# A change to a kernel

A Trainium2 kernel in raw Bass. Each change is traced through the code before it is run; then its result is given, and at the end why.

## The inputs

From the reference program:

~~~python
D_MODEL = 1024
BATCH = 1
SEQ = 512
DEPTH = 2
DEC_BATCH = 8
DEC_SEQ = 8
PAST_LEN = 256
PAGE_SIZE = 128
SSD_HEADS = 6
SSD_HEAD_DIM = 64
SSD_INNER = SSD_HEADS * SSD_HEAD_DIM
SSD_GROUPS = 2
SSD_STATE = 128
SSD_CONV = 4
SSD_CONV_DIM = SSD_INNER + 2 * SSD_GROUPS * SSD_STATE
SSD_CHUNK = 64
GLA_HEADS = 4
GLA_HEAD_K = 32
GLA_HEAD_V = 64
GLA_DK = GLA_HEADS * GLA_HEAD_K
GLA_DV = GLA_HEADS * GLA_HEAD_V
GLA_GATE_RANK = 16
GLA_TAU = 16.0
GLA_CHUNK = 16
ATT_HEADS = 6
ATT_HEAD_DIM = 64
ATT_DIM = ATT_HEADS * ATT_HEAD_DIM
DILATION_PATTERNS = ((128, 1), (512, 4), (2048, 16))
ATT_MAX_WINDOW = 2048
ATT_KEYS = DILATION_PATTERNS[0][0] // DILATION_PATTERNS[0][1] + 1
ATT_Q_BLOCK = 64
D_MIX = SSD_INNER + GLA_DV + ATT_DIM
IN_SPLITS = (SSD_INNER, SSD_CONV_DIM, SSD_HEADS,
             GLA_DK, GLA_DK, GLA_DV, GLA_DV, GLA_GATE_RANK,
             ATT_DIM, ATT_DIM, ATT_DIM)
D_IN_PROJ = sum(IN_SPLITS)
D_FF = ((8 * D_MODEL // 3 + 127) // 128) * 128
~~~

The reference program's inputs, by name, type and shape:

~~~text
x_prompt: float32 [1, 512, 1024]
x_sample: float32 [8, 8, 1024]
c_prompt: float32 [1, 1024]
c_sample: float32 [8, 1024]
state_ssd: float32 [2, 8, 6, 64, 128]
state_ssd_conv: float32 [2, 8, 3, 896]
state_gla: float32 [2, 8, 4, 32, 64]
cache_attn_k: float32 [2, 8, 256, 6, 64]
cache_attn_v: float32 [2, 8, 256, 6, 64]
w_in: float32 [2, 1024, 3222]
w_out: float32 [2, 1024, 1024]
ssd_conv_w: float32 [2, 4, 896]
ssd_conv_b: float32 [2, 896]
ssd_dt_bias: float32 [2, 6]
ssd_a_log: float32 [2, 6]
ssd_d: float32 [2, 6]
ssd_norm_w: float32 [2, 384]
gla_w_gate: float32 [2, 16, 128]
gla_b_gate: float32 [2, 128]
gla_norm_w: float32 [2, 64]
norm_w: float32 [2, 3, 1024]
w_mod: float32 [2, 1024, 9216]
b_mod: float32 [2, 9216]
ffn1_w_in: float32 [2, 1024, 5632]
ffn1_w_out: float32 [2, 2816, 1024]
ffn2_w_in: float32 [2, 1024, 5632]
ffn2_w_out: float32 [2, 2816, 1024]
norm_f: float32 [1024]
~~~

## The kernel

This version passes the check below. Parts that the changes do not touch are left out, as marked.

~~~python
import math
from contextlib import ExitStack
import concourse.bass as bass
from concourse import mybir
F32 = mybir.dt.float32
F32R = mybir.dt.float32r
I32 = mybir.dt.int32
ALU = mybir.AluOpType
ACT = mybir.ActivationFunctionType
AX = mybir.AxisListType
D = 1024
DEPTH = 2
SEQ = 512
NB, NI = 8, 8
TS = NB * NI
T = SEQ + TS
HALF = T // 2
P = 128
# ... lines 19 to 32 left out
AH, AD = 6, 64
AI = AH * AD
NJ = AH * AD // P
NCH = SEQ // P
NTT = NCH + 1
NEG = -1e30
splits = (SI, CT * P, SH, GH * GK, GH * GK, GDV, GDV, RANK, AI, AI, AI)
# ... lines 40 to 64 left out
def projection_groups():
    out = []
    for u, (kind, c0, width) in enumerate(IN_UNITS):
        nth = sum(1 for k, _, _ in IN_UNITS[:u] if k == kind)
        if kind in ("av", "gv"):
            out += [(u, kind, "token", t, nth) for t in range(NTT)]
# ... lines 71 to 88 left out
def program(nc, A, O):
    ctx = ExitStack()
    with ctx:
# ... lines 92 to 98 left out
        def sem(name):
            if name not in stage_sems:
                stage_sems[name] = stage_ctx.enter_context(nc.semaphore(name))
            return stage_sems[name]
# ... lines 103 to 123 left out
        tri8 = sb("tri8", [TS, TS])
# ... lines 125 to 130 left out
        PS = ctx.enter_context(nc.psum_tensor("PS", [P, 8, 512], F32))
        MASKS = (("levm", 8 * P), ("nwin", SEQ), ("ndec", PAST + TS), ("rmask", T), ("hmask", GDV), ("bd64", P), ("gts", P),
                 ("tri", P))
# ... lines 134 to 140 left out
        nwin, ndec, rmask, hmask, bd64, gts, tri = [mask(n) for n, _ in MASKS[1:]]
# ... lines 142 to 174 left out
        IN_W = DT * T + (CT * (T + CONV - 1) + CT * NB * (NI + CONV - 1) + CT * (CONV - 1 + NB * (CONV - 1))) \
            + 2 * T + NJ * T + NTT * AI + T + NTT * GDV + 2 * (DT * T + P - TS)
# ... lines 177 to 198 left out
        def unit_kind(n):
# ... lines 200 to 205 left out
            half, r = divmod(m, HF + DT)
# ... lines 207 to 217 left out
        def load_unit(e, n, i=0):
# ... lines 219 to 223 left out
            dst = slot_view(wslot, n).rearrange("p (k n) -> p k n", n=w)
            if kind[0] == "up":
                v = dram_rows(A[f"ffn{kind[1]}_w_in"], l).rearrange("p k (g n) -> p k g n", g=2)
                for g in range(2):
                    e.dma_start(dst[:, g * DT:(g + 1) * DT], v[:, :, g, bass.ds((kind[2] * HF + kind[3] + 2 * i) * P, P)])\
# ... lines 229 to 233 left out
            elif kind[0] == "in" and IN_UNITS[kind[1]][0] == "lr":
                for a, b, c0 in ((0, DT_AT, O_LR), (DT_AT, w, O_DT)):
                    e.dma_start(dst[:, :, a:b], dram_rows(A["w_in"], l)[:, :, c0:c0 + b - a]).then_inc(w_ready[n % 2], 16)
# ... lines 237 to 241 left out
            for a, b in ((0, cut), (cut, k)):
                e.dma_start(dst[:, a:b], v[:, k0 + a:k0 + b, bass.ds(c0, w)]).then_inc(w_ready[n % 2], 16)
# ... lines 244 to 288 left out
        def load_mod(e, l, dst, t, k0, k1):
            return e.dma_start(dst, dram_rows(A["w_mod"], l)[:, k0:k1, bass.ds(t * P, MW)])
# ... lines 291 to 351 left out
        with ExitStack() as st:
            N_SETUP_MODS = 2 * DT // MODC + 1
            xin, wm, xsq, cin, nfr, prow = scoped(
                st, "setup", [(NTT, D), (4, DT * MW), (DT, T), (1, D), (1, P), (2 * DEPTH, P)])
            own(st, "opening_weights", [P, X_BASE + 3 * XW + 2 * SLOT - NTT * D - 4 * DT * MW - DT * T - D - P - 2 * DEPTH * P])
# ... lines 357 to 383 left out
            def _(e):
# ... lines 385 to 397 left out
                link(e.affine_select(out=tri[:], in_=ones[:], compare_op=ALU.is_ge, fill=0.0,
# ... lines 399 to 412 left out
            def _(e):
# ... lines 414 to 418 left out
                for lay in range(DEPTH):
                    rows, crow = prow[:, 2 * lay, :], prow[:, 2 * lay + 1, :]
                    def load(dst, src):
                        e.dma_start(dst, src).then_inc(sem("params_loaded"), 16)
# ... lines 423 to 446 left out
            def _(e):
# ... lines 448 to 453 left out
                e.wait_ge(s_in, 16 * NTT)
# ... lines 455 to 494 left out
            def _(e):
# ... lines 496 to 513 left out
                for k in range(7):
# ... lines 515 to 517 left out
                    link(e.tensor_tensor(levm[:, 1 + k, :], t0, tri[:], ALU.mult))
                link(e.tensor_tensor(levm[:, 1, :], levm[:, 1, :], ident[:], ALU.add))
                link(e.tensor_scalar(t0, xf, float(NI), None, ALU.is_lt))
                link(e.tensor_tensor(tri8[:], tri[0:TS, 0:TS], t0[0:TS, 0:TS], ALU.mult))
# ... lines 522 to 641 left out
        def tail_dve(e, q, m, banks, first_done, second_done, opening, before=lambda: None):
# ... lines 643 to 674 left out
        def ffn_block(l, q, k, m_gate, n0, next_units, pending):
# ... lines 676 to 678 left out
            if True:
# ... lines 680 to 757 left out
                with nc.Block(no_gpsimd_drain=True) as block:
# ... lines 759 to 946 left out
                    def _(e):
# ... lines 948 to 961 left out
                        def copy(g, m, dst, bank, done):
# ... lines 963 to 965 left out
                            e.activation(dst, PS[:, bank, 0:HALF], ACT.Copy).then_inc(snap, 1)
# ... lines 967 to 1332 left out
        for l in range(DEPTH):
# ... lines 1334 to 1348 left out
            (dt_x, dt_abs, dt_pos, dt_one, dt_ln, dt_eq, dt_, a_) = [tiny[:, i, 0:NTT * SH] for i in range(8)]
            bias6, alog6, dcol, te = tiny[:, 8, 0:SH], tiny[:, 9, 0:SH], tiny[:, 10, 0:NJ], tiny[:, 11, 0:SH]
            dec, decN, d6 = tiny[:, 11, 8:8 + 2 * SH], tiny[:, 12, 0:NJ * NB], tiny[:, 13, 0:SH]
# ... lines 1352 to 1355 left out
            akT, av = scoped(att_in, "att_in", [(NJ, T), (NTT, AI)])
            gla_in2 = gla_in.enter_context(ExitStack())
            glr, gv = scoped(gla_in2, "gla_in", [(1, T), (NTT, GDV)])
# ... lines 1359 to 1391 left out
            W, kEt, wg = carve(mix_t, [(GH, SEQ), (NTT, P), (1, P)])
# ... lines 1393 to 1417 left out
            group_of_tile = {g[4] - NJ: n for n, g in enumerate(groups) if g[1] == "zx"}
            ATT_FROM = last_group[max(u for u, x in enumerate(IN_UNITS) if x[0] in ("aqk", "av"))] + 1
            CONV_ORDER = [g[4] - NJ for g in groups if g[1] == "zx" and g[4] >= NJ]
            CIN_AT = 6
            def conv_of(s):
                i, odd = divmod(s - CIN_AT - 2, 2)
# ... lines 1424 to 1427 left out
            def group_at(s):
                n, part = divmod(s - DENSE_LAG, 2)
                return (ATT_FROM + n, part) if n >= 0 and ATT_FROM + n < NG else (None, 0)
            with nc.Block(no_gpsimd_drain=True) as block:
                @block.sync
                def _(e):
                    for dst, name in ((bias6, "ssd_dt_bias"), (alog6, "ssd_a_log"), (d6, "ssd_d")):
                        e.dma_start(dst, A[name][bass.ds(l, 1)].to_broadcast([P, SH])).then_inc(sem("ssd_params"), 16)
# ... lines 1436 to 1441 left out
                    for n in range(u_in + 2, u_out + 2):
                        if n == u_in + 4:
                            clear_retired(e)
                        if n == u_in + 11:
# ... lines 1446 to 1455 left out
                            for t in range(NTT):
                                for m in range(ATT_FROM - 2 * NTT + t, ATT_FROM, NTT):
                                    e.wait_ge(kept_by[m], kept_no[m])
                                if t < NCH:
                                    dst = O["v_p"][bass.ds(l, 1), 0, t * P:(t + 1) * P].rearrange("a t h d -> (a t) (h d)")
                                else:
                                    dst = O["v_s"][bass.ds(l, 1)].rearrange("a b i h d -> (a b i) (h d)")
                                e.dma_start(dst, av[0:P if t < NCH else TS, t, :]).then_inc(sem("v_stored"), 16)
                        load_unit(e, n)
                    e.wait_ge(sem("gla_stored"), 16 * 2 * GH)
                    e.wait_ge(sem("v_stored"), 16 * NTT)
# ... lines 1467 to 1477 left out
                def _(e):
# ... lines 1479 to 1498 left out
                    def gate_in():
# ... lines 1500 to 1506 left out
                        for c in range(NTT):
                            nt = P if c < NCH else TS
                            ins = e.matmul(PS[0:nt, 6, c * SH:(c + 1) * SH], glr[DT_AT:DT_AT + SH, c * P:c * P + nt],
# ... lines 1510 to 1564 left out
                    def gla_sample_out():
# ... lines 1566 to 1572 left out
                        for h in range(GH):
                            p2, h2 = divmod(h, 2)
# ... lines 1575 to 1599 left out
                    def scores(u):
                        h, i = divmod(u, NCH)
# ... lines 1602 to 1614 left out
                    def values(u):
                        h, i = divmod(u, NCH)
# ... lines 1617 to 1680 left out
                def keep(e, n, on_scalar):
# ... lines 1682 to 1684 left out
                    def move(dst, src, f=None, scale=1.0):
                        if on_scalar:
                            return e.activation(dst, src, ACT.Copy if f is None else f, scale=scale)
                        if scale != 1.0:
                            return e.tensor_scalar(dst, src, scale, None, ALU.mult)
                        return e.tensor_copy(dst, src)
                    nt = P if c < NCH else TS
                    if kind == "aqk":
                        ins = move(halves((aqT if m < NJ else akT)[:, m % NJ, :]), bank2(b))
# ... lines 1694 to 1703 left out
                    elif kind in ("av", "gv"):
                        width = IN_UNITS[u][2]
                        dst = av[0:nt, c, m * width:(m + 1) * width] if kind == "av" else gv[0:nt, c, :]
                        ins = move(dst, PS[0:nt, b, 0:width])
# ... lines 1708 to 1718 left out
                def _(e):
# ... lines 1720 to 1739 left out
                    def o_copy(u):
                        h, i = divmod(u, NCH)
# ... lines 1742 to 1824 left out
                def _(e):
# ... lines 1826 to 1906 left out
                    def dt_out():
# ... lines 1908 to 1920 left out
                        e.scalar_tensor_tensor(out=by_head(a_), in0=by_head(dt_), scalar=-1.0, in1=bc(alog6, 1, NTT),
# ... lines 1922 to 2082 left out
                        if s in (1, 4):
                            gla_norm(s // 4)
                        if s == CIN_AT:
                            e.wait_ge(sem("gla_stored"), 16 * 2 * GH)
                            e.wait_ge(sem("cin_turned"), 1)
                            e.tensor_copy(Us[:, :, :, 0:CONV - 1],
                                          PS[:, 7, 0:CT * NC3].rearrange("p (c b r) -> p c b r", c=CT, b=NB))\
                                .then_inc(sem("cin_kept"), 1)
                        if conv_of(s) is not None:
                            taps(conv_of(s))
            scope.close()
            gla_in2.close()
            end_stage()
            scope = ExitStack()
            ring, qbd, KT, Sd, PTd, ktok, rows = scoped(
                scope, "dec", [(4, 2, AI), (NJ, 2, P), (2, NJ, PAST), (NJ, PAST + TS), (NJ, 3 * P), (2, AI), (1, CT * P)])
            (h0T, xdt, Bt, Gm, E_, EC, cbm, xdE, xdEs, ST, Btm, aexp, yb) = scoped(
                scope, "ssd", [(2, SI), (2, SI), (2, SG * SN), (2, SH * P), (2, SH, P), (2, SH, P), (SG, P),
# ... lines 2101 to 2106 stand in the diff
            dec_scores, new_scores = PSf[:, 0:NJ * PAST], PSf[:, NJ * PAST:NJ * (PAST + TS)]
            ring_loaded = [sem(f"ring_loaded{i}") for i in range(4)]
            ORD = [0, 1, 2, NCH, 3]
            NP_ = len(ORD)
            NK = 2 * NP_
            KEYS_AT = [(0, 1), (2, 3), (4, 5), (6, 7)]
            NKB = len(KEYS_AT)
            VALUES_AT = {NK - 3: (0, 1), NK - 2: (2, 3, 4), NK - 1: (5, 6, 7)}
            NEW_BANKS = (2, 3, 0)
            ssd_stored = sem("ssd_stored")
            def prompts_before(p):
                return sum(1 for c in ORD[:p] if c < NCH)
            def tok(c):
                return (slice(c * P, (c + 1) * P), P) if c < NCH else (slice(SEQ, T), TS)
            with nc.Block(no_gpsimd_drain=True) as block:
                @block.sync
                def _(e):
                    def cache(name, b):
                        return A[name][bass.ds(l, 1), b].rearrange("a (s p) h d -> p (a s) (h d)", p=P)
                    for b in range(4):
                        e.dma_start(ring[:, b], cache("cache_attn_k", b)).then_inc(ring_loaded[b], 16)
                    clear_retired(e)
                    for t in range(NTT):
                        e.wait_ge(sem("ktok_kept"), t + 1)
                        if t < NCH:
# ... lines 2132 to 2138 stand in the diff
                    e.dma_start(O["conv_s"][bass.ds(l, 1)].rearrange("a b r n -> (a b r) n"),
                                rows[CONV - 1:NTAIL, :]).then_inc(sem("rows_stored"), 16)
# ... lines 2141 to 2146 stand in the diff
                    for b in range(NB):
                        if b < 4:
                            e.wait_ge(sem("ky_turned"), b + 5)
                        else:
                            e.wait_ge(sem("v_used"), b - 3)
                        e.dma_start(ring[:, b % 4], cache("cache_attn_v", b)).then_inc(ring_loaded[b % 4], 16)
                    for b in range(NB):
                        e.wait_ge(sem("ssd_new"), b + 1)
                        e.dma_start(O["ssd_s"][bass.ds(l, 1), b].rearrange("a (j t) p n -> (t p) (a j) n", t=2),
                                    h0n[:, b]).then_inc(ssd_stored, 16)
# ... lines 2157 to 2164 stand in the diff
                    e.memset(qbd[:], 0.0).then_inc(sem("qbd_zero"), 1)
                    e.memset(ST[:, 0, :], 0.0).then_inc(sem("ssd_zero"), 1)
                @block.tensor
                def _(e):
                    def turn_x(p):
                        c = ORD[p]
                        s, n = tok(c)
                        if p >= 2:
                            e.wait_ge(sem("ssd_state"), 2 * prompts_before(p - 1))
                        for j in range(NJ):
                            ins = e.transpose(PS[0:n, 7, j * P:(j + 1) * P], xc[:, j, s], ident[:])
                        ins.then_inc(sem("x_turned"), 1)
                    def segments(k):
                        p, g = divmod(k, 2)
                        c = ORD[p]
                        s, n = tok(c)
                        gt = gts[:] if c < NCH else gt8[:]
                        gm = Gm[:, p % 2, :].rearrange("p (h t) -> p h t", t=P)[0:n, g * R3:(g + 1) * R3, 0:n]
                        e.wait_ge(sem("gm_ready"), p + 1)
                        if k >= 1:
                            e.wait_ge(sem("ssd_exps"), k)
                            e.wait_ge(sem("cbm_ready"), k)
                        if g == 1 and p >= 1:
                            e.wait_ge(sem("y_kept"), p)
                        e.matmul(PS[0:n, 4, 0:R3 * n], gt, gm, start=True, stop=True)
                        e.matmul(PS[0:n, 6, R3 * P:R3 * P + n], xc[:, 3 + g, s], xc[:, 5 + g, s], start=True, stop=True)
                        e.matmul(PS[:, 5, 0:R3 * n], ones[0:n, :], gm, start=True, stop=True)
                        if c == NCH and g == 0:
                            e.matmul(PS[0:n, 5, 200:200 + SH], gt, a_[0:n, NCH * SH:NTT * SH], start=True, stop=True)
                            e.wait_ge(sem("aexp_ready"), 1)
                            for j in range(NJ):
                                e.matmul(PS[:, 5, 208 + j * NB:208 + (j + 1) * NB],
                                         aexp[0:TS, 2 * j:2 * j + 2, :].rearrange("p a b -> p (a b)"), bsel[:],
                                         start=True, stop=True)
                        e.transpose(PS[0:n, 5, R3 * P:R3 * P + P], xc[:, 3 + g, s], ident[:]).then_inc(sem("seg_done"), 1)
                    def outputs(p):
                        c = ORD[p]
# ... lines 2202 to 2207 stand in the diff
                            e.wait_ge(sem("ssd_state"), 2 * c)
                        if c == 0:
                            e.wait_ge(sem("ssd_zero"), 1)
                        for h in range(SH):
                            j, h2 = divmod(h, 2)
                            o = PS[h2 * 64:(h2 + 1) * 64, 6, j * n:(j + 1) * n]
                            e.matmul(o, xdt[0:n, p % 2, h * SP_:(h + 1) * SP_], E_[0:n, p % 2, h, 0:n],
                                     start=(c < NCH or j == 0), stop=False, skip_group_check=True)
                            if c < NCH:
                                ins = e.matmul(o, ST[:, c % 2, h * SP_:(h + 1) * SP_], EC[:, p % 2, h, :], start=False,
                                               stop=True, skip_group_check=True)
                        if c < NCH:
                            ins.then_inc(sem("y_done"), 1)
                    def local(p):
                        if p + 1 < NP_:
                            e.wait_ge(sem("xdt_ready"), p + 2)
                        for g in range(SG):
                            ins = e.matmul(PS[:, 7, g * R3 * SP_:(g + 1) * R3 * SP_], Bt[:, p % 2, g * SN:(g + 1) * SN],
                                           xdE[:, g * R3 * SP_:(g + 1) * R3 * SP_], start=True, stop=True)
                        ins.then_inc(sem("ssd_local"), 1)
                    def turn_h0(b):
                        if b == 0:
                            e.wait_ge(sem("dec_pt_kept"), NJ)
                            e.wait_ge(sem("h0_loaded"), 16 * NB)
                        if b >= 2:
                            e.wait_ge(sem("h0T_kept"), b - 1)
                        for j in range(NJ):
                            ins = e.transpose(PS[:, 2 + b % 2, j * P:(j + 1) * P], h0n[:, b, j, :], ident[:])
                        ins.then_inc(sem("h0_turned"), 1)
                    def old_state_out(p, b):
                        e.wait_ge(sem("h0T_kept"), b + 1)
                        for h in range(SH):
                            j, h2 = divmod(h, 2)
# ... lines 2241 to 2245 left out
                    def new_states(half):
                        if half == 0:
                            e.wait_ge(sem("batches_ready"), 1)
                            e.wait_ge(sem("dec_pt_kept"), NJ)
# ... lines 2250 to 2253 left out
                        for h in range(SH):
                            j, h2 = divmod(h, 2)
                            g = h // R3
# ... lines 2257 to 2260 left out
                    def turn_ktok(t):
                        nt = P if t < NCH else TS
                        if t >= 2:
                            e.wait_ge(sem("ktok_kept"), t - 1)
                        for j in range(NJ):
                            ins = e.transpose(PS[0:nt, t % 2, j * P:(j + 1) * P], akT[:, j, t * P:t * P + nt], ident[:])
# ... lines 2267 to 2287 left out
                    def scores(b):
                        if b == 0:
                            e.wait_ge(sem("ktok_kept"), NTT)
# ... lines 2291 to 2293 left out
                        for j in range(NJ):
# ... lines 2295 to 2297 left out
                    def scores_of_new():
                        for j in range(NJ):
# ... lines 2300 to 2303 left out
                    def turn_p(j):
                        e.wait_ge(sem("dec_p_ready"), j + 1)
                        e.transpose(PS[:, j, 0:P], Sd[:, j, 0:P], ident[:])
                        e.transpose(PS[:, j, P:2 * P], Sd[:, j, P:2 * P], ident[:])
                        e.transpose(PS[0:TS, j, 2 * P:3 * P], Sd[:, j, PAST:PAST + TS], ident[:])\
                            .then_inc(sem("dec_pt_turned"), 1)
                    def values_of_new():
                        e.wait_ge(sem("dec_pt_kept"), NJ)
                        for j in range(NJ):
                            e.matmul(PS[:, 1, j * P:(j + 1) * P], av[0:TS, NCH, j * P:(j + 1) * P],
                                     PTd[0:TS, j, 2 * P:3 * P], start=(j == 0), stop=False, skip_group_check=True)
                    def values(b):
                        e.wait_ge(ring_loaded[b % 4], 16 * (2 + b // 4 + 1))
                        for j in range(NJ):
                            for s in range(2):
                                at = j * P + b * 16
                                ins = e.matmul(PS[:, 1, at:at + 16], ring[:, b % 4, s, j * P:(j + 1) * P],
                                               PTd[:, j, s * P + b * 16:s * P + (b + 1) * 16], start=False,
                                               stop=(b == NB - 1 and s == 1), skip_group_check=True)
                        ins.then_inc(sem("v_used"), 1)
                    turn_x(0)
                    segments(0)
                    for t in range(NTT):
                        turn_ktok(t)
                        if t == 1:
# ... lines 2329 to 2359 stand in the diff
                                local(p)
                            else:
                                for b in range(NB):
                                    if 2 <= b + 1 < NB:
                                        turn_h0(b + 1)
                                    old_state_out(p, b)
                    def y_sums(h):
                        for g in range(SG):
                            ins = e.matmul(PS[:, 4 + 2 * h + g, 0:HALF], ones[:], halves(xc[:, 2 * g, :])[:, h, :],
                                           start=True, stop=True)
                        ins.then_inc(sem("y_sumsq"), 1)
                    e.wait_ge(sem("ssd_exps"), NK)
                    e.wait_ge(sem("y_summed"), 3)
                    y_sums(0)
                    new_states(1)
                    e.wait_ge(sem("ssd_state"), 2 * NCH)
                    e.wait_ge(sem("dec_o_kept"), 2)
                    for j in range(NJ):
                        ins = e.transpose(PS[:, 1, j * P:(j + 1) * P], ST[:, NCH % 2, j * P:(j + 1) * P], ident[:])
                    ins.then_inc(sem("st_turned"), 1)
                    e.wait_ge(sem("y_summed"), NP_)
                    e.wait_ge(sem("y_kept"), NP_)
                    y_sums(1)
                @block.scalar
                def _(e):
                    def exps(k):
                        p, g = divmod(k, 2)
                        c = ORD[p]
                        _, n = tok(c)
                        hs = slice(g * R3, (g + 1) * R3)
                        e.wait_ge(sem("seg_done"), k + 1)
# ... lines 2391 to 2393 left out
                        e.activation(E_[0:n, p % 2, hs, 0:n], PS[0:n, 4, 0:R3 * n].rearrange("p (h t) -> p h t", t=n), ACT.Exp)
                        e.activation(EC[:, p % 2, hs, 0:n], PS[:, 5, 0:R3 * n].rearrange("p (h t) -> p h t", t=n), ACT.Exp)
                        if c == NCH and g == 0:
                            e.activation(te[0:n, :], PS[0:n, 5, 200:200 + SH], ACT.Exp)
                            e.activation(decN, PS[:, 5, 208:208 + NJ * NB], ACT.Exp)
                        e.activation(Bt[0:n, p % 2, g * SN:(g + 1) * SN], PS[0:n, 5, R3 * P:R3 * P + P], ACT.Copy)\
# ... lines 2400 to 2412 left out
                        e.activation(h0T[:, b % 2, :], PS[:, 2 + b % 2, 0:SI], ACT.Copy).then_inc(sem("h0T_kept"), 1)
                    def squares(p):
                        s, n = tok(ORD[p])
                        e.wait_ge(sem("y_gated"), p + 1)
                        e.activation(xc[:, 0:NJ, s], zT[:, :, s], ACT.Square).then_inc(sem("y_squares"), 1)
                    e.preload_act_table(ACT.Exp)
                    for k in range(NK):
                        p, g = divmod(k, 2)
                        exps(k)
                        if k == 0:
                            e.wait_ge(sem("rows_turned"), 1)
                            e.activation(rows[0:NTAIL, 0:512], PS[0:NTAIL, 2, :], ACT.Copy).then_inc(sem("rows_kept"), 1)
                            e.activation(rows[0:NTAIL, 512:CT * P], PS[0:NTAIL, 3, 0:CT * P - 512], ACT.Copy)\
                                .then_inc(sem("rows_kept"), 1)
                        for b in KEYS_AT[k] if k < NKB else ():
                            keep_keys(b)
                        if g == 1 and p >= 1:
                            squares(p - 1)
# ... lines 2431 to 2437 stand in the diff
                                             accum_out=rsumd[:, j:j + 1]).then_inc(sem("dec_exps"), 1)
                    e.preload_act_table(ACT.Sqrt)
                    def y_root(h):
                        e.wait_ge(sem("y_sumsq"), h + 1)
                        for g in range(SG):
                            e.activation(halves(xc[:, 3 + g, :])[:, h, :], PS[:, 4 + 2 * h + g, 0:HALF], ACT.Sqrt,
                                         scale=float(SG) / SI, bias=epsc[:])
                    e.wait_ge(sem("v_used"), NB)
                    for h2 in range(2):
                        r = slice(h2 * AD, (h2 + 1) * AD)
                        e.activation(aqT[r, :, SEQ:T].rearrange("p j (b i) -> p j b i", i=NI),
                                     PS[r, 1, 0:SI].rearrange("p (j b i) -> p j b i", j=NJ, i=16)
# ... lines 2450 to 2457 stand in the diff
                    for kt in READY:
                        e.wait_ge(sem("dec_o_kept"), 2)
                        e.activation(mix_tile(0, kt), mix[:, kt, :], ACT.Copy).then_inc(sem("mix_hi"), 1)
                    e.wait_ge(sem("st_turned"), 1)
                    e.activation(stT[:], PS[:, 1, 0:SI].rearrange("p (j n) -> p j n", n=P), ACT.Copy)\
                        .then_inc(sem("stT_kept"), 1)
                    y_root(1)
                @block.vector
                def _(e):
                    link = Link(e, "dec_step")
                    def heads(x):
                        return x.rearrange("p (h q) -> p h q", q=SP_)
                    def steps(p):
                        c = ORD[p]
                        _, n = tok(c)
                        if p >= 2:
                            e.wait_ge(sem("seg_done"), 2 * (p - 1))
                        e.tensor_tensor(Gm[:, p % 2, :].rearrange("p (h t) -> p h t", t=P)[0:n, :, 0:n],
                                        bc(tri[:] if c < NCH else tri8[:], 1, SH),
                                        bc(a_[0:n, c * SH:(c + 1) * SH], 2, n), ALU.mult).then_inc(sem("gm_ready"), 1)
                    def times_dt(p):
                        c = ORD[p]
                        _, n = tok(c)
                        e.wait_ge(sem("x_turned"), p + 1)
                        if p >= 2:
# ... lines 2483 to 2497 stand in the diff
                            e.wait_ge(sem("ssd_local"), prompts_before(p))
                        end = E_[0:n, p % 2, hs, P - 1:P].to_broadcast([n, R3, SP_]) if c < NCH else bc(te[0:n, hs], 2, SP_)
                        e.tensor_tensor(heads((xdE if c < NCH else xdEs)[0:n, half]), heads(xdt[0:n, p % 2, half]), end,
                                        ALU.mult).then_inc(sem("ends_used"), 1)
                        if c < NCH:
                            at = (p % 2) * SH + g * R3
                            e.tensor_copy(dec[:, at:at + R3].unsqueeze(2), EC[:, p % 2, hs, P - 1:P])\
                                .then_inc(sem("decay_kept"), 1)
                        e.wait_ge(sem("cbm_ready"), k + 1)
                        e.wait_ge(sem("ends_used"), k + 1)
                        e.tensor_tensor(E_[0:n, p % 2, hs, 0:n], E_[0:n, p % 2, hs, 0:n], bc(cbm[0:n, g, 0:n], 1, R3), ALU.mult)
                        if c < NCH:
                            e.wait_ge(sem("decay_kept"), 2 * prompts_before(p) + g + 1)
                        e.tensor_tensor(EC[:, p % 2, hs, 0:n], EC[:, p % 2, hs, 0:n], bc(xc[:, 5 + g, s], 1, R3), ALU.mult)\
                            .then_inc(sem("ssd_parts"), 1)
                    def state(p):
                        c = ORD[p]
                        old, new = ST[:, c % 2, :], ST[:, (c + 1) % 2, :]
                        if c == 0:
                            e.wait_ge(sem("ssd_zero"), 1)
                        else:
                            e.wait_ge(sem("y_done"), ORD.index(c - 1) + 1)
                        e.wait_ge(sem("ssd_parts"), 2 * p + 2)
# ... lines 2521 to 2526 left out
                    def gated(p):
                        s, n = tok(ORD[p])
                        e.wait_ge(sem("y_done"), p + 1)
                        at = (p % 2) * NJ
                        for j in range(NJ):
# ... lines 2532 to 2535 left out
                        e.tensor_tensor(zT[:, :, s], yb[:, at:at + NJ, 0:n], zT[:, :, s], ALU.mult).then_inc(sem("y_gated"), 1)
                    def sum_squares_of(p):
                        s, n = tok(ORD[p])
                        e.wait_ge(sem("y_squares"), p + 1)
                        for t, a, z in ((0, 0, 64), (2, 64, P)):
                            ins = e.tensor_tensor(xc[a:z, t, s], xc[a:z, t, s], xc[a:z, 1, s], ALU.add)
                        ins.then_inc(sem("y_summed"), 1)
                    def new_state(b):
                        half, q = divmod(b, NB // 2)
                        e.wait_ge(sem("ssd_new_local"), half + 1)
                        for j in range(NJ):
                            ins = e.scalar_tensor_tensor(out=h0n[:, b, j, :], in0=h0n[:, b, j, :],
                                                         scalar=decN[:, j * NB + b:j * NB + b + 1],
                                                         in1=PS[:, NEW_BANKS[j], q * P:(q + 1) * P], op0=ALU.mult, op1=ALU.add)
                        ins.then_inc(sem("ssd_new"), 1)
                    steps(0)
                    times_dt(0)
                    e.wait_ge(sem("qbd_zero"), 1)
                    for h2 in range(2):
                        for m in range(2):
                            r = slice(h2 * AD, (h2 + 1) * AD)
                            dst = qbd[r, :, m, :].rearrange("p j (g q i) -> p j g q i", q=4, i=NI)[:, :, :, 2 * m + h2, :]
                            src = aqT[r, :, SEQ:T].rearrange("p j (g q i) -> p j g q i", q=2, i=NI)[:, :, :, m, :]
                            e.tensor_copy(dst, src).then_inc(sem("qbd_ready"), 1)
# ... lines 2560 to 2574 stand in the diff
                                                   in1=grT[:, p2, :], op0=ALU.mult, op1=ALU.mult)
                        if k == NK - 3:
# ... lines 2577 to 2590 stand in the diff
                                e.tensor_scalar(Sd[:, j, :], Sd[:, j, :], rsumd[:, j:j + 1], None, ALU.mult)\
                                    .then_inc(sem("dec_p_ready"), 1)
                            for j in range(NJ):
                                e.wait_ge(sem("dec_pt_turned"), j + 1)
# ... lines 2595 to 2601 stand in the diff
                                new_state(b)
                        if g == 1:
                            if ORD[p] < NCH:
                                state(p)
# ... lines 2606 to 2619 stand in the diff
            end_stage()
            ORDER = READY + [0, 1, 2]
            with nc.Block(no_gpsimd_drain=True) as block:
                @block.sync
                def _(e):
                    for n in range(u_out + 2, u_ffn2 + 2):
                        load_unit(e, n)
                    e.wait_ge(ssd_stored, 16 * (NB + 1))
                    clear_retired(e)
                @block.tensor
                def _(e):
                    def out_weights(n):
                        return [x[n % 2].rearrange("p (k n) -> p k n", k=DT) for x in out_w]
                    def mix_parts(kt):
                        return [(halves(mix_tile(0, kt))[:, h, :], halves(mix_tile(1, kt))[:, h, :]) for h in range(2)]
                    def part(d, kts):
                        n = u_out + d // 2
                        e.wait_ge(w_split, n + 1)
# ... lines 2638 to 2717 left out
        with ExitStack() as st:
            hf, yt = scoped(st, "final", [(DT, T), (NTT, D)])
            with nc.Block() as block:
                q = "out_"
                @block.scalar
                def _(e):
                    second_root(e, q)
                    for t in range(NTT):
# ... lines 2726 to 2730 left out
                def _(e):
                    second_sums(e, q)
                    for t in range(NTT):
# ... lines 2734 to 2745 left out
                def _(e):
# ... lines 2747 to 2761 left out
                    for t in range(2, NTT):
                        keep_y(t)
                @block.sync
                def _(e):
                    clear_retired(e)
                    for t in range(NTT):
# ... lines 2768 to 2774 left out
                    e.wait_ge(sem("y_stored"), 16 * NTT)
# ... lines 2776 to 2801 left out
~~~

## The check

Each version is built for the chip and then run in the instruction-level simulator with its race detector on. The run must end, and the outputs must be finite and agree with the reference within bounds. A version can fail by a data race, a semaphore race, a deadlock, NaN or inf, wrong values, a read of memory that it has not written, or a refusal by the build. The simulator fills memory that was never written with NaN and refuses most reads of bytes that still belong to an earlier tile.

## Change 1, to the kernel above

~~~diff
--- before.py
+++ after.py
@@ -2101,6 +2101,8 @@
                                (1, SI), (1, SI), (2, SI), (NB // 2, SG * SN), (SH, SP_), (2 * NJ, P)])
             h0n, stT = scoped(scope, "ssd_out", [(NB, NJ, P), (NJ, P)])
             rows, xdE, xdEs = rows[:, 0, :], xdE[:, 0, :], xdEs[:, 0, :]
+            def key_rows(t):
+                return ktok[:, t, :] if t < 2 else h0n[:, t - 2].rearrange("p j n -> p (j n)")
             nmaxd, rsumd = small[:, 2 * NU:2 * NU + NJ], small[:, 2 * NU + NJ:2 * NU + 2 * NJ]
             R3 = SH // SG
             PSf = PS.rearrange("p b n -> p (b n)")
@@ -2132,7 +2134,7 @@
                             dst = O["k_p"][bass.ds(l, 1), 0, t * P:(t + 1) * P].rearrange("a t h d -> (a t) (h d)")
                         else:
                             dst = O["k_s"][bass.ds(l, 1)].rearrange("a b i h d -> (a b i) (h d)")
-                        e.dma_start(dst, ktok[0:P if t < NCH else TS, t % 2, :]).then_inc(sem(f"k_stored{t % 2}"), 16)
+                        e.dma_start(dst, key_rows(t)[0:P if t < NCH else TS]).then_inc(sem("k_stored"), 16)
                     e.wait_ge(sem("rows_kept"), 2)
                     e.dma_start(O["conv_p"][bass.ds(l, 1), 0].rearrange("a r n -> (a r) n"),
                                 rows[0:CONV - 1, :]).then_inc(sem("rows_stored"), 16)
@@ -2141,6 +2143,7 @@
                     for b in range(4, NB):
                         e.wait_ge(sem("ky_turned"), b - 3)
                         e.dma_start(ring[:, b % 4], cache("cache_attn_k", b)).then_inc(ring_loaded[b % 4], 16)
+                    e.wait_ge(sem("k_stored"), 16 * NTT)
                     for b in range(NB):
                         e.dma_start(h0n[:, b], A["state_ssd"][bass.ds(l, 1), b]
                                     .rearrange("a (j t) p n -> (t p) (a j) n", t=2)).then_inc(sem("h0_loaded"), 16)
@@ -2157,8 +2160,6 @@
                     e.wait_ge(sem("stT_kept"), 1)
                     e.dma_start(O["ssd_p"][bass.ds(l, 1), 0].rearrange("a (j t) p n -> (t p) (a j) n", t=2), stT[:])\
                         .then_inc(ssd_stored, 16)
-                    e.wait_ge(sem("k_stored0"), 16 * 3)
-                    e.wait_ge(sem("k_stored1"), 16 * 2)
                     e.wait_ge(sem("rows_stored"), 32)
                 @block.gpsimd
                 def _(e):
@@ -2202,6 +2203,8 @@
                         s, n = tok(c)
                         e.wait_ge(sem("xdt_ready"), p + 1)
                         e.wait_ge(sem("ssd_parts"), 2 * p + 2)
+                        if 2 * p + 1 == NKB + 1:
+                            e.wait_ge(sem("cbm_ready"), 2 * p + 3)
                         if p >= 1:
                             e.wait_ge(sem("y_kept"), p)
                         if 1 <= c < NCH:
@@ -2329,31 +2332,36 @@
                             turn_tails()
                     for k in range(NK):
                         p, g = divmod(k, 2)
-                        if g == 1 and k + 1 < NK:
+                        if k == NKB + 1:
                             segments(k + 1)
-                        if k == NKB + 1:
-                            for j in range(NJ):
-                                turn_p(j)
                         for b in KEYS_AT[k] if k < NKB else ():
                             turn_keys(b)
                             if b >= 1:
                                 scores(b - 1)
+                            if g == 1 and b == KEYS_AT[k][0]:
+                                segments(k + 1)
                         if k == NKB:
                             scores(NB - 1)
                             scores_of_new()
-                        if k == NKB + 2:
-                            turn_h0(0)
-                            turn_h0(1)
                         if k == NK - 3:
                             values_of_new()
                         for b in VALUES_AT.get(k, ()):
                             values(b)
+                            if k == NK - 3 and b == 0:
+                                segments(k + 1)
                         if k == NK - 2:
                             new_states(0)
+                        if k == NKB + 2:
+                            segments(k + 1)
                         if g == 0 and p + 1 < NP_:
                             turn_x(p + 1)
-                        if g == 0:
+                        if g == 0 and k != NKB + 2:
                             segments(k + 1)
+                        if k == NKB + 2:
+                            for j in range(NJ):
+                                turn_p(j)
+                            turn_h0(0)
+                            turn_h0(1)
                         if g == 1:
                             outputs(p)
                             if ORD[p] < NCH:
@@ -2431,7 +2439,7 @@
                         if k == NK - 3:
                             for b in range(NB):
                                 keep_h0(b)
-                        if k == NKB + 1:
+                        if k == NKB + 2:
                             for j in range(NJ):
                                 e.wait_ge(sem("dec_neg_max"), 1)
                                 e.activation(Sd[:, j, :], Sd[:, j, :], ACT.Exp, scale=-1.0, bias=nmaxd[:, j:j + 1],
@@ -2450,8 +2458,7 @@
                                      [:, :, :, h2 * NI:(h2 + 1) * NI], ACT.Copy).then_inc(sem("dec_o_kept"), 1)
                     squares(NP_ - 1)
                     y_root(0)
-                    for t in range(2):
-                        e.wait_ge(sem(f"k_stored{t}"), 16 * (3 - t))
+                    e.wait_ge(sem("k_stored"), 16 * NTT)
                     e.wait_ge(sem("rows_stored"), 32)
                     e.wait_ge(sem("y_done"), NP_)
                     out_hi(e, u_out)
@@ -2483,15 +2490,21 @@
                             e.wait_ge(sem("y_done"), p - 1)
                         e.tensor_tensor(heads(xdt[0:n, p % 2, :]), heads(PS[0:n, 7, 0:SI]),
                                         bc(dt_[0:n, c * SH:(c + 1) * SH], 2, SP_), ALU.mult).then_inc(sem("xdt_ready"), 1)
+                    def causal(k):
+                        p, g = divmod(k, 2)
+                        c = ORD[p]
+                        _, n = tok(c)
+                        e.wait_ge(sem("seg_done"), k + 1)
+                        if k >= 2:
+                            e.wait_ge(sem("ssd_parts"), k - 1)
+                        e.tensor_tensor(cbm[0:n, g, 0:n], PS[0:n, 6, R3 * P:R3 * P + n],
+                                        tri[:] if c < NCH else tri8[:], ALU.mult).then_inc(sem("cbm_ready"), 1)
                     def parts(k):
                         p, g = divmod(k, 2)
                         c = ORD[p]
                         s, n = tok(c)
                         hs = slice(g * R3, (g + 1) * R3)
                         half = slice(g * R3 * SP_, (g + 1) * R3 * SP_)
-                        e.wait_ge(sem("seg_done"), k + 1)
-                        e.tensor_tensor(cbm[0:n, g, 0:n], PS[0:n, 6, R3 * P:R3 * P + n],
-                                        tri[:] if c < NCH else tri8[:], ALU.mult).then_inc(sem("cbm_ready"), 1)
                         e.wait_ge(sem("ssd_exps"), k + 1)
                         e.wait_ge(sem("xdt_ready"), p + 1)
                         if c < NCH and p >= 1:
@@ -2560,15 +2573,17 @@
                     for t in range(NTT):
                         nt = P if t < NCH else TS
                         e.wait_ge(sem("ktok_turned"), t + 1)
-                        if t >= 2:
-                            e.wait_ge(sem(f"k_stored{t % 2}"), 16 * (t // 2))
-                        e.tensor_copy(ktok[0:nt, t % 2, :], PS[0:nt, t % 2, 0:AI]).then_inc(sem("ktok_kept"), 1)
+                        e.tensor_copy(key_rows(t)[0:nt], PS[0:nt, t % 2, 0:AI]).then_inc(sem("ktok_kept"), 1)
                     e.tensor_copy(aexp[0:TS], bc(a_[0:TS, NCH * SH:NTT * SH], 2, SP_)).then_inc(sem("aexp_ready"), 1)
                     for k in range(NK):
                         p, g = divmod(k, 2)
-                        if g == 0 and p + 1 < NP_:
+                        if g == 0 and p + 1 < NP_ and k != NKB + 2:
                             steps(p + 1)
+                        if k not in (NKB + 1, NKB + 2):
+                            causal(k)
                         parts(k)
+                        if k == NKB + 2:
+                            steps(p + 1)
                         if k in (1, 3):
                             p2 = k // 2
                             e.scalar_tensor_tensor(out=grT[:, p2, :], in0=oT[:, p2, :], scalar=cols[:, R_GNORM:R_GNORM + 1],
@@ -2577,14 +2592,18 @@
                             e.tensor_tensor(Btm[0:TS], bc(Bt[0:TS, p % 2, :], 1, NB // 2), bc(batch4, 2, SG * SN), ALU.mult)\
                                 .then_inc(sem("batches_ready"), 1)
                         if k == NKB:
+                            times_dt(p + 1)
+                            causal(k + 1)
                             e.wait_ge(sem("dec_scored"), 1)
                             for a, z, src in ((0, PAST, dec_scores), (PAST, PAST + TS, new_scores)):
                                 e.scalar_tensor_tensor(out=Sd[:, :, a:z], in0=src.rearrange("p (j s) -> p j s", j=NJ),
                                                        scalar=-scale, in1=bc(ndec[:, a:z], 1, NJ), op0=ALU.mult, op1=ALU.add)\
                                     .then_inc(sem("dec_neg"), 1)
+                        if k == NKB + 1:
+                            causal(k + 1)
                             e.wait_ge(sem("dec_neg"), 2)
                             e.tensor_reduce(nmaxd, Sd[:], AX.X, ALU.min).then_inc(sem("dec_neg_max"), 1)
-                        if k == NKB + 1:
+                        if k == NKB + 2:
                             e.wait_ge(sem("dec_exps"), NJ)
                             link(e.reciprocal(rsumd, rsumd))
                             for j in range(NJ):
@@ -2595,7 +2614,7 @@
                                 e.tensor_copy(PTd[:, j, 0:PAST], PS[:, j, 0:PAST])
                                 e.tensor_copy(PTd[0:TS, j, PAST:PAST + P], PS[0:TS, j, PAST:PAST + P])\
                                     .then_inc(sem("dec_pt_kept"), 1)
-                        if g == 0 and p + 1 < NP_:
+                        if g == 0 and p + 1 < NP_ and k != NKB:
                             times_dt(p + 1)
                         if k == NK - 2:
                             for b in range(NB // 2):
@@ -2606,14 +2625,15 @@
                             gated(p)
                             if p >= 1:
                                 sum_squares_of(p - 1)
-                    for b in range(NB // 2, NB):
+                    sum_squares_of(NP_ - 1)
+                    for b in range(NB // 2, NB // 2 + 2):
                         new_state(b)
-                        if b == NB // 2:
-                            sum_squares_of(NP_ - 1)
                     out_lo(e, u_out)
                     for n, kt in enumerate(READY[:2]):
                         e.wait_ge(sem("mix_hi"), n + 1)
                         e.tensor_tensor(mix_tile(1, kt), mix[:, kt, :], mix_tile(0, kt).bitcast(F32), ALU.subtract)
+                    for b in range(NB // 2 + 2, NB):
+                        new_state(b)
             scope.close()
             att_in.close()
             gla_in.close()
~~~

### Trace

1. Hunks in order.
- `key_rows(t)`: ktok for t<2, `h0n[:, t - 2]` for t=2..4.
- Sync key store uses `key_rows`, with one semaphore `k_stored`.
- Sync waits `k_stored` 80 before the h0 loads. The old waits at the block's end go.
- `outputs` gains a `cbm_ready` wait for p=2.
- Tensor loop: `segments` moves inside the key and value loops; `turn_p` moves to k=6, and `turn_h0(0/1)`, already at k=6, now come after it.
- Scalar: Sd exps move from k=5 to k=6. The `k_stored` wait is merged.
- Vector: `causal` is split from `parts`; `cbm` is written early for k=5 and 6; `steps(4)` moves after parts(6).
- `ktok_kept` copies lose their slot wait. `times_dt(3)` and `causal(5)` come before `dec_scored`, `causal(6)` before the reduce, and softmax finishing moves to k=6.
- The tail has `sum_squares_of(4)` first, and new_state(6,7) after `out_lo`.

2. Constants: NP_=5, NK=10, NKB=4, ORD=[0,1,2,4,3]. Decode tokens are p=3, so k=6 and 7.

3. Key rows. Each h0n slot is [P, 3, 128], rearranged to 384 = AI columns, so the shapes match. Vector writes t=2,3,4 into h0n slots 0,1,2, and sync reads each after `ktok_kept` t+1. For t=4, 64 rows are written and 64 read. Could an h0 load overwrite a row still being stored? `e.wait_ge(sem("k_stored"), 16 * NTT)` asks for all five stores' 80 increments. Any mixture of partial increments stays below 80, so the Trainium skill's rule in DMA: Bandwidth & Descriptors, that only the full count means landed, is satisfied. The load DMAs are issued after it. ktok slots 0 and 1 are now written once each, so the dropped slot wait has nothing left to guard. PSUM reuse at t≥2 still has `ktok_kept` t-1 in `turn_ktok`. h0n is allocated in this stage, before the block.

4. Removed end waits: sync met 80 earlier, and scalar waits 80 before `out_hi`. No printed line keeps the names `k_stored0/1`.

5. Tensor order by hand.
- k=0: keys 0, 1, turn_x(1), segments(1).
- k=1: turn_keys(2), scores(1), segments(2), turn_keys(3), scores(2), outputs(0), local(0).
- k=3: turn_keys(6), scores(5), segments(4), turn_keys(7), scores(6), outputs(1).
- k=4: scores(7), new scores, turn_x(3), segments(5).
- k=5: segments(6), outputs(2), local(2).
- k=6: segments(7), turn_x(4), turn_p, turn_h0(0,1).
- k=7: values(0), segments(8), values(1), outputs(3).
- k=8: values, new_states(0), segments(9).
Each of segments 0..9 is issued exactly once.

6. Vector: causal(0..4) at their own k, causal(5) at k=4, causal(6) at k=5, then causal(7..9). Each runs once, so `cbm_ready` k+1 names causal(k). Is `cbm[g]` overwritten before use? causal(5) waits `ssd_parts` 4, after parts(3); causal(6) waits 5, after parts(4). Those were the previous users of slots 1 and 0. The read side waits `cbm_ready` k+1.

7. Bank 6. `causal(k)` reads columns 384 and up while `outputs` writes 0:384 of the same bank, a collision if simultaneous (PSUM — Partial Sum Buffer: disjoint columns do not help). For p=0: segments(2) precedes outputs(0), yet causal(2) comes after `gated(0)`, which waits `y_done` 1. For p=1, causal(4) follows gated(1). For p=2, causal(6) precedes gated(2), so nothing old orders it; the new `if 2 * p + 1 == NKB + 1` is 5 == 5 and waits `cbm_ready` 7, exactly causal(6). For p=3, causal(8) follows gated(3). Causal(2p+1) is covered by `ssd_parts` 2p+2. The collision suspicion ends at that added wait.

8. Does that wait make a cycle? outputs(2) needs causal(6), which needs `seg_done` 7 from segments(6), issued just ahead of it. segments(6) needs exps(5) and causal(5), and causal(5) needs only segments(5). parts(5) needs `ssd_exps` 6 and `ssd_local` 2. It resolves.

9. segments(7) writes banks 4 to 6 and waits `ssd_exps` 7, `cbm_ready` 7 and `y_kept` 3, so gated(2) has read bank 6. segments(8) waits `cbm_ready` 8; vector reaches causal(7) after gated(2). The decode group of outputs(3) opens after segments(8), and segments(9) waits `y_kept` 4. No `start=True` falls inside that open group.

10. k=4 on vector: steps(3) waits `seg_done` 4, then causal(4), parts(4). times_dt(3) waits `x_turned` 4, and turn_x(3) waits `ssd_state` 4 from state(1). turn_x comes after the scores, whose inputs are key copies on scalar, not this later vector work. Bank 7 is safe because local(2) waits `xdt_ready` 4. xdt slot 1 is guarded by `y_done` 2.

11. k=5/6: the reduce waits `dec_neg` 2. Scalar runs exps(6), then the Sd exps on `dec_neg_max`. Vector: parts(6) needs `ssd_exps` 7, available before those exps. steps(4) waits `seg_done` 6, releasing Gm slot 0. Vector then waits `dec_exps`. Tensor's segments(7) and turn_x(4) need `cbm_ready` 7, `ssd_exps` 7 and `ssd_state` 6, all earlier. turn_p(j) follows `dec_p_ready`; turn_h0(0) waits `dec_pt_kept` 3, which vector gives before times_dt(4). No cycle appears.

12. Inserted segments in key loops: segments(2) needs exps(1) and causal(1). Scalar does exps(1) before keep_keys(2), so it is not behind turn_keys(3). segments(4) needs exps(3), before keep_keys(6). The wait lines inside `turn_keys` and `keep_keys` are left out; with slots alternating, keep(3) can only need scores(1) and keep(7) scores(5), both issued earlier.

13. k=7: scalar's exps(7) precedes keep_h0, so segments(8) gets `ssd_exps` 8. steps(4) gave `gm_ready` 5. values_of_new opens bank 1, which segments(8) never touches.

14. Tail: sum_squares_of(4) waits `y_squares` 5; scalar gives it after `v_used` 8 and `y_gated` 5, neither needing the moved new_state calls. new_states(1) banks are read by new_state(4..7). Between them `out_lo` and the mix subtracts run, needing scalar's `out_hi` and `mix_hi`. Scalar stops for `st_turned` only after all `mix_hi`. Does `out_lo` overwrite h0n or decN? Its body and addresses are left out. h0n is stored until `ssd_stored` in the next block, so the former code already kept `out_lo` off it; decN's placement relative to it is not shown.

15. Weighing: the riskiest new access is causal(6) reading bank 6 next to outputs(2), closed by the `cbm_ready` 7 wait; next is h0n holding key rows, closed by `k_stored` 80. The residue is the hidden bodies of `exps`, `out_lo` and the key helpers. The forecast is that the version passes.

Verdict before the run: it passes the check (chance of passing: 83 in 100).

### Result

The version passed the check. It also gave the right result on a Trainium2 chip.

## Why change 1 passed

A near version failed with a data race:

~~~text
PsumBankConflict: PSUM bank conflict (core 0): DVE READ(PS) and the earlier PE WRITE(PS) both use PSUM bank 6, partitions 0-31, and nothing orders them: the earlier instruction is PE instruction #5194 and engine DVE is only synchronized with PE instructions through #5184.
Prior Instruction I-8080 :  PE Matmult out=[dt.float32@PS_set+3328:[[4096, 64], [1, 128]]] in=[dt.float32@ssd_0_set+5632:[[10624, 128], [1, 128]], dt.float32@ssd_0_set+7936:[[10624, 128], [1, 64]]] start_tensor_calc=False stop_tensor_calc=True tile_size=(128, 64) tile_position=(0, 0) 
[cut]
~~~

From that version to this one:

~~~diff
--- before.py
+++ after.py
@@ -2204,4 +2204,6 @@
                         e.wait_ge(sem("xdt_ready"), p + 1)
                         e.wait_ge(sem("ssd_parts"), 2 * p + 2)
+                        if 2 * p + 1 == NKB + 1:
+                            e.wait_ge(sem("cbm_ready"), 2 * p + 3)
                         if p >= 1:
                             e.wait_ge(sem("y_kept"), p)
~~~

The weak place is PSUM bank 6 at the end of chunk p=2. `segments(6)` is issued ahead of `outputs(2)`, as it was before the change, but `causal(6)` now runs at k=5, before `parts(6)`. It reads columns from `R3 * P` = 384 while `outputs(2)` writes columns 0 to 383 of that bank. `seg_done` 7 only orders `causal(6)` after `segments(6)`. `ssd_parts` 6 only covers `causal(5)`. For p=0, 1 and 3 the next `causal` comes after `gated(p)`, which waits for `y_done`; `causal(6)` comes before `gated(2)`. With NKB=4, `if 2 * p + 1 == NKB + 1:` picks p=2 and `e.wait_ge(sem("cbm_ready"), 2 * p + 3)` waits for 7, the increment of `causal(6)`.

The near version lacks just these two lines. Its PE write at PS+3328 is bank 6, column 256, 64 partitions from 0, `stop_tensor_calc=True`: the `ST`/`EC` matmul of h=4. It is the tenth matmul of `outputs`, and #5194 is ten past #5184, likely the last transpose of `segments(6)`. The DVE read is then likely `causal(6)`; the message does not name it. The deciding rule is the message's: two engines in one bank and partitions need an order. PSUM — Partial Sum Buffer agrees, disjoint columns included.

The trace in hindsight. The forecast was right. Step 7 decided it: it walked each chunk and found that only `causal(6)` precedes its `gated`, so the added wait carries the order.

Step 8 is false in "causal(5) needs only segments(5)": `causal(5)` also waits for `ssd_parts` 4, as step 6 says. Its "segments(6) needs exps(5) and causal(5)" leaves out `gm_ready` 4, from `steps(3)` at k=4, and `aexp_ready` 1, given before the vector loop. All of these come earlier, so no cycle arises.

Step 12 guessed the left-out waits of `turn_keys` and `keep_keys`; step 14 rested on the unprinted `out_lo` and `out_hi`. The simulator run settles those doubts for this schedule in the simulator; the chip's right result is separate evidence.

To carry over. When a change moves a vector read of a PSUM bank ahead of the wait that used to follow the matmuls into that bank, list for each chunk which semaphore still orders read and matmuls, disjoint columns included.
